# A change to a kernel

A Trainium2 kernel in Tile. Each change is traced through the code before it is run; then its result is given, and at the end why.

## The inputs

From the reference program:

~~~python
D_MODEL = 1024
BATCH = 1
SEQ = 256
DEPTH = 2
HEAD_DIM = 64
FOX_HEADS = 8
FOX_WIDTH = FOX_HEADS * HEAD_DIM
DIFF_HEADS = 4
DIFF_QK_WIDTH = DIFF_HEADS * 2 * HEAD_DIM
DIFF_V_DIM = 2 * HEAD_DIM
DIFF_V_WIDTH = DIFF_HEADS * DIFF_V_DIM
IN_SPLIT_SIZES = (FOX_WIDTH, FOX_WIDTH, FOX_WIDTH, FOX_HEADS, DIFF_QK_WIDTH, DIFF_QK_WIDTH, DIFF_V_WIDTH, D_MODEL, D_MODEL)
IN_SPLIT_POINTS = tuple(int(p) for p in np.cumsum(IN_SPLIT_SIZES)[:-1])
N_IN = int(sum(IN_SPLIT_SIZES))
FOX_V_OFFSET = 2 * FOX_WIDTH
DIFF_V_OFFSET = 3 * FOX_WIDTH + FOX_HEADS + 2 * DIFF_QK_WIDTH
BLOCK_Q = 128
REL_BUCKETS = 32
REL_MAX_DISTANCE = 128
FGATE_BIAS_INIT = 3.0
D_FF = 2816
N_EXPERTS = 8
TOP_K = 2
D_FF_EXPERT = 3584
LN_EPS = 1e-5
SUBLN_EPS = 1e-5
DEEPNORM_ALPHA = (2.0 * DEPTH) ** 0.25
DEEPNORM_BETA = (8.0 * DEPTH) ** -0.25
N_DENSE = (DEPTH + 1) // 2
N_MOE = DEPTH // 2
kernel_name = 'hybrid_fox_diffattn_deepnorm_moe'
~~~

The reference program's inputs, by name, type and shape:

~~~text
x: float32 [1, 256, 1024]
ln_in_g: float32 [1024]
ln_in_b: float32 [1024]
w_in: float32 [2, 1024, 5128]
b_fgate: float32 [2, 8]
lam_q1: float32 [2, 64]
lam_k1: float32 [2, 64]
lam_q2: float32 [2, 64]
lam_k2: float32 [2, 64]
subln_g: float32 [2, 128]
w_branch_fox: float32 [2, 512, 1024]
w_branch_diff: float32 [2, 512, 1024]
w_out: float32 [2, 1024, 1024]
ln_mix_g: float32 [2, 1024]
ln_mix_b: float32 [2, 1024]
rel_bias: float32 [32, 4]
w_ffn_gate_up: float32 [1, 1024, 5632]
w_ffn_down: float32 [1, 2816, 1024]
w_router: float32 [1, 1024, 8]
w_expert_gate_up: float32 [1, 8, 1024, 7168]
w_expert_down: float32 [1, 8, 3584, 1024]
ln_ffn_g: float32 [2, 1024]
ln_ffn_b: float32 [2, 1024]
~~~

## The kernel

This version passes the check below. Parts that the changes do not touch are left out, as marked.

~~~python
import math
from contextlib import ExitStack
import numpy as np
import concourse.bass as bass
from concourse import mybir
F32 = mybir.dt.float32
F32R = mybir.dt.float32r
BF = mybir.dt.bfloat16
I32 = mybir.dt.int32
AF = mybir.ActivationFunctionType
OP = mybir.AluOpType
AX = mybir.AxisListType.X
D = 1024
S = 256
DEPTH = 2
KT = D // 128
FOX = 512
D_FF = 2816
FK = D_FF // 128
NE = 8
FE = 3584
ALPHA = (2.0 * DEPTH) ** 0.25
EPS = 1e-5
# ... lines 24 to 30 stand in the diff
    n = np.maximum(dist, 0)
    large = 16 + (np.log(np.maximum(n, 1) / 16.0) / math.log(8.0) * 16.0).astype(np.int64)
    bucket = np.where(n < 16, n, np.minimum(large, 31))
# ... lines 34 to 40 stand in the diff
    rows[16:24, 3] = 1.0
    rows[24:32, 4] = 1.0
# ... lines 43 to 48 stand in the diff
        self.tc, self.nc, self.a = tc, tc.nc, a
        self.const = ctx.enter_context(tc.tile_pool(name="const", bufs=1))
        self.wp = ctx.enter_context(tc.tile_pool(name="wp", bufs=3))
        self.keep = ctx.enter_context(tc.tile_pool(name="keep", bufs=2))
        self.dram = ctx.enter_context(tc.tile_pool(name="scr", bufs=1, space=bass.MemoryType.DRAM))
        self.ps = ctx.enter_context(tc.tile_pool(name="ps", bufs=2, space=bass.MemoryType.PSUM))
        self.nraw, self.nw = 4, 3
    def bank(self, tag, bufs):
        return self.ps.tile([128, 512], F32, name=tag, tag=tag, bufs=bufs)
    def mm_bank(self):
        return self.bank("mm", 4)
    def tp_bank(self):
        return self.bank("tp", 2)
    def aux_bank(self):
        return self.bank("aux", 2)
    def mm(self, out, lhsT, rhs, start, stop):
        self.nc.tensor.matmul(out, lhsT, rhs, start=start, stop=stop)
    def gran(self, name, dt=F32):
        return self.wk.tile([128, 1024], dt, name=name, tag="g", bufs=self.ng)
    def hgran(self, name, dt=F32):
        return self.keep.tile([128, 1024], dt, name=name, tag="hT", bufs=4)
    def hrow(self, name, dt=F32):
        return self.keep.tile([128, D], dt, name=name, tag="h", bufs=4)
    def piece(self, src):
        nc = self.nc
        A, B = src.shape[1], src.shape[2]
        n = A * B
        raw = self.wp.tile([128, PW], F32, name="raw", tag="raw", bufs=self.nraw)
        nc.sync.dma_start(raw[:, :n].rearrange("p (a b) -> p a b", b=B), src)
        hi = self.wp.tile([128, PW], F32R, name="whi", tag="whi", bufs=self.nw)
        lo = self.wp.tile([128, PW], F32R, name="wlo", tag="wlo", bufs=self.nw)
        nc.scalar.activation(hi[:, :n], raw[:, :n], AF.Copy)
        nc.vector.tensor_sub(lo[:, :n], raw[:, :n], hi[:, :n].bitcast(F32))
        return (hi[:, :n].rearrange("p (a b) -> p a b", b=B),
                lo[:, :n].rearrange("p (a b) -> p a b", b=B))
    def tok(self, out, xT, k0, w, t, c0, c1, first, last):
        wh, wl = w
        n = wh.shape[1]
        xh, xl = xT
        for i in range(n):
            h = xh(k0 + i, t)
            self.mm(out, h, wh[:, i, c0:c1], first and i == 0, False)
            self.mm(out, h, wl[:, i, c0:c1], False, False)
            self.mm(out, xl(k0 + i, t), wh[:, i, c0:c1], False, last and i == n - 1)
    def feat(self, out, xT, k0, w, c0):
        wh, wl = w
# ... lines 95 to 101 left out
    def split(self, hi, lo, src):
        self.nc.scalar.activation(hi, src, AF.Copy)
        self.nc.vector.tensor_sub(lo, src, hi.bitcast(F32))
    def wide(self, name, gran):
        t = {}
        for part in "hl":
            for half in range(2):
                t[part, half] = gran(name + part + str(half), F32R)
        def get(part):
            def f(kt, tt):
                g = t[part, kt // 4]
                c = (kt % 4) * 256
                if tt is None:
                    return g[:, c:c + 256]
                return g[:, c + tt * 128:c + tt * 128 + 128]
            return f
        return t, (get("h"), get("l"))
    def put_T(self, t, src, kt0, tt):
# ... lines 120 to 122 left out
        half = kt0 // 4
# ... lines 124 to 130 left out
        nc.vector.tensor_scalar(yi, v.bitcast(I32), 1, None, op0=OP.logical_shift_right)
        nc.vector.tensor_scalar(yi, yi, -1, 0x5F3759DF, op0=OP.mult, op1=OP.add)
        for _ in range(3):
# ... lines 134 to 149 left out
    def layer_norm(self, r, gb):
# ... lines 151 to 157 left out
        nc.vector.tensor_scalar(ve, mv[:, 1:2], EPS, None, op0=OP.add)
        rstd = self.rsqrt(ve, 1)
        nc.vector.scalar_tensor_tensor(r, r, mv[:, 0:1], gb[0], op0=OP.subtract, op1=OP.mult)
        nc.vector.scalar_tensor_tensor(r, r, rstd, gb[1], op0=OP.mult, op1=OP.add)
        return r
    def setup(self):
        nc, a, c = self.nc, self.a, self.const
        pool = nc.gpsimd
        def pattern(name, shape, dt, base_val, cmp, fill, base, step, mult):
            x = c.tile(shape, dt, name=name)
            pool.memset(x, base_val)
            pool.affine_select(out=x, in_=x, compare_op=cmp, fill=fill, base=base,
                               pattern=[[step, shape[1]]], channel_multiplier=mult)
            return x
        self.ident = pattern("ident", [128, 128], F32, 0.0, OP.not_equal, 1.0, 0, -1, 1)
        anti = pattern("anti", [128, 128], F32, 0.0, OP.not_equal, 1.0, -127, 1, 1)
        self.uo = pattern("uo", [128, 256], F32, 1.0, OP.is_ge, 0.0, 0, 1, -1)
        mask = pattern("mask", [128, 128], F32, 0.0, OP.is_ge, BIG, 0, -1, 1)
        below = pattern("below", [128, 128], F32, 1.0, OP.is_gt, 0.0, 0, 1, -1)
        self.identb = c.tile([128, 128], BF, name="identb")
        nc.vector.tensor_copy(self.identb, self.ident)
        self.antir = c.tile([128, 128], F32R, name="antir")
        nc.vector.tensor_copy(self.antir, anti)
        self.maskb = c.tile([128, 128], BF, name="maskb")
        nc.vector.tensor_copy(self.maskb, mask)
        self.belowb = c.tile([128, 128], BF, name="belowb")
        nc.vector.tensor_copy(self.belowb, below)
        self.onesb = c.tile([128, 128], BF, name="onesb")
        pool.memset(self.onesb, 1.0)
# ... lines 187 to 192 stand in the diff
                           pattern=[[1, 8], [-1, 8]], channel_multiplier=0)
        self.lx = []
        for t in range(2):
# ... lines 196 to 202 stand in the diff
        rel = self.wk.tile([32, 4], F32, name="rel", bufs=1)
        nc.gpsimd.dma_start(rel, a["rel_bias"])
        hot = self.wk.tile([128, 512], F32, name="hot", tag="p", bufs=2)
        nc.gpsimd.dma_start(hot[:32, :384], a["c_band"][0:32])
        far = self.wk.tile([128, 512], F32, name="far", tag="p", bufs=2)
        nc.gpsimd.dma_start(far[:4, :384], a["c_band"][32:36])
        b = self.mm_bank()
        self.mm(b[:4, :384], rel, hot[:32, :384], True, True)
        band = self.wk.tile([128, 512], F32, name="band", tag="pT", bufs=2)
        nc.vector.tensor_add(band[:4, :384], b[:4, :384], far[:4, :384])
        scr = self.dram.tile([4, 384], F32, name="scr")
        nc.gpsimd.dma_start(scr, band[:4, :384])
# ... lines 215 to 222 stand in the diff
        nc, a = self.nc, self.a
        def bc(ap, n, name):
            x = self.wk.tile([128, n], F32, name=name, bufs=1)
            nc.gpsimd.dma_start(x, bass.AP(tensor=ap.tensor, offset=ap.offset, ap=[[0, 128], [1, n]]))
            return x
        lam_init = 0.8 - 0.6 * math.exp(-0.3 * l)
# ... lines 229 to 231 left out
        s2 = self.wk.tile([128, 2], F32, name="lam_s", bufs=1)
        for i in range(2):
            nc.vector.tensor_mul(lam4[2 * i], lam4[2 * i], lam4[2 * i + 1])
            nc.vector.tensor_reduce(s2[:, i:i + 1], lam4[2 * i], axis=AX, op=OP.add)
        nc.scalar.activation(s2, s2, AF.Exp)
        neg = self.wk.tile([128, 1], F32, name="lam_n", bufs=1)
        nc.vector.scalar_tensor_tensor(neg, s2[:, 1:2], -lam_init, s2[:, 0:1], op0=OP.add, op1=OP.subtract)
        nc.vector.tensor_scalar(sub, sub, 1.0 - lam_init, None, op0=OP.mult)
        return bf, neg, sub
    def forget(self, x):
# ... lines 242 to 245 left out
        nc.vector.scalar_tensor_tensor(e, x, -1.0, x, op0=OP.mult, op1=OP.min)
        nc.scalar.activation(e, e, AF.Exp)
        nc.vector.tensor_scalar(u, e, 1.0, None, op0=OP.add)
        nc.scalar.activation(ln, u, AF.Ln)
        nc.vector.tensor_scalar(w, u, -1.0, None, op0=OP.add)
        nc.vector.tensor_sub(w, e, w)
        nc.vector.reciprocal(c, u)
# ... lines 253 to 268 left out
        nc.vector.tensor_scalar(R, chf, r[:, 0:1], r[:, 2:3], op0=OP.mult, op1=OP.add)
        nc.vector.scalar_tensor_tensor(L, cl, r[:, 1:2], R, op0=OP.mult, op1=OP.add)
        nc.vector.tensor_scalar(R, chf, r[:, 3:4], r[:, 5:6], op0=OP.mult, op1=OP.add)
        nc.vector.scalar_tensor_tensor(R, cl, r[:, 4:5], R, op0=OP.mult, op1=OP.add)
        RA = []
        for b in range(2):
            x = self.hrow("cum_RA", F32R).rearrange("p (h k) -> p h k", k=256)
            nc.vector.tensor_tensor(x, R[:, None, :].to_broadcast([128, 4, 256]),
                                    r[:, 6 + 4 * b:10 + 4 * b, None].to_broadcast([128, 4, 256]), op=OP.mult)
            RA.append(x)
        return L, RA
    def softmax(self, b, n, w, tag):
# ... lines 281 to 283 left out
        nc.vector.tensor_reduce(m[:, :n], b3, axis=AX, op=OP.max, negate=True)
# ... lines 285 to 290 left out
    def blocks_T(self, p):
        b = self.tp_bank()
        for i in range(4):
            self.nc.tensor.transpose(b[:, i * 128:(i + 1) * 128], p[:, i * 128:(i + 1) * 128], self.ident)
        pT = self.wk.tile([128, 512], F32, name="pT", tag="pT", bufs=2)
        self.nc.scalar.activation(pT, b, AF.Copy)
        return pT
    def mixer(self, l, xT):
        nc, a, tc = self.nc, self.a, self.tc
        w = a["w_in"][l].rearrange("(k p) n -> p k n", p=128)
# ... lines 301 to 313 stand in the diff
            nc.vector.tensor_add(fg[:, t], vps[t, 1][:, 252:260], bf)
            nc.scalar.activation(v["f", t][:, 0:260], vps[t, 0][:, :260], AF.Copy)
            nc.scalar.activation(v["f", t][:, 260:512], vps[t, 1][:, :252], AF.Copy)
        qk = {}
        def proj(nm, c0, scale):
            qk[nm] = self.gran(nm)
            for i in range(2):
                wpc = self.piece(w[:, :, c0 + 256 * i:c0 + 256 * i + 256])
                b = self.mm_bank()
                for j in range(2):
                    self.feat(b[:, j * 256:(j + 1) * 256], xT, 0, wpc, j * 128)
                nc.scalar.activation(qk[nm][:, i * 512:(i + 1) * 512], b, AF.Copy, scale=scale)
# ... lines 326 to 330 left out
        for i in range(2):
            wpc = self.piece(w[:, 4 * i:4 * i + 4, C_DV:C_DV + 512])
            for t in range(2):
                if i == 0:
                    dps[t] = self.mm_bank()
                self.tok(dps[t], xT, 4 * i, wpc, t, 0, 512, i == 0, i == 1)
        for t in range(2):
            v["d", t] = self.wk.tile([128, 512], F32, name="dv", tag="v", bufs=4)
            nc.scalar.activation(v["d", t], dps[t], AF.Copy)
        proj("dq", C_DQ, 0.125)
        proj("dk", C_DK, 1.0)
        y = [self.gran(f"y{t}") for t in range(2)]
        for t in range(2):
            o = self.mm_bank()
# ... lines 345 to 372 left out
        for t in range(2):
            o = self.mm_bank()
            kw = 128 * (t + 1)
            for g, n in ([(0, 4)] if t == 0 else [(0, 2), (2, 2)]):
# ... lines 377 to 392 left out
                for i in range(n):
                    cs = slice(i * kw, (i + 1) * kw)
# ... lines 395 to 414 left out
        gate = {}
        for nm, c0 in (("a", C_GA), ("b", C_GB)):
            for half in range(2):
                gate[nm, half] = self.gran(f"gate{nm}")
        for i in range(4):
            for nm, c0 in (("a", C_GA), ("b", C_GB)):
                wpc = self.piece(w[:, :, c0 + 256 * i:c0 + 256 * i + 256])
# ... lines 422 to 432 left out
        for i in range(2):
            wpc = [self.piece(wb[j][:, :, 512 * i:512 * i + 512]) for j in range(2)]
            for jp in range(2):
                parts = []
# ... lines 437 to 446 left out
                cs = slice(jp * 512, jp * 512 + 512)
# ... lines 448 to 452 left out
    def residual(self, h, acc, t, gb):
        r = self.hrow("h")
        for hf in range(2):
            cs = slice(hf * 512, hf * 512 + 512)
            self.nc.vector.scalar_tensor_tensor(r[:, cs], h[:, cs], ALPHA, acc[hf], op0=OP.mult, op1=OP.add)
        return self.layer_norm(r, gb)
    def out_norm(self, h, xT, wsrc, nk, per, g, b, together):
        gb = self.gb_load(g, b)
        np_ = nk // per
        ps = {}
        hs = []
# ... lines 464 to 474 left out
        tt, hT = self.wide("hT", self.hgran)
        for t in range(2):
# ... lines 477 to 479 left out
            hs.append(hn)
            for q in range(2):
                self.put_T(tt, hn[:, q * 512:(q + 1) * 512], 4 * q, t)
        return hs, hT
    def ffn(self, xT):
# ... lines 485 to 487 left out
        for i in range(11):
            if i % 2 == 0:
                for part in "hl":
                    hg[part, i // 2] = self.gran("hf" + part, F32R)
            b = []
            for c0 in (256 * i, D_FF + 256 * i):
                wpc = self.piece(w[:, :, c0:c0 + 256])
                bk = self.mm_bank()
                for j in range(2):
                    self.feat(bk[:, j * 256:(j + 1) * 256], xT, 0, wpc, j * 128)
                b.append(bk)
            s = self.wk.tile([128, 512], F32, name="silu", tag="p", bufs=2)
            nc.scalar.activation(s, b[0], AF.Silu)
            nc.vector.tensor_mul(s, s, b[1])
            cs = slice((i % 2) * 512, (i % 2) * 512 + 512)
            self.split(hg["h", i // 2][:, cs], hg["l", i // 2][:, cs], s)
        def get(part):
            def f(kt, t):
                c = (kt % 4) * 256 + t * 128
# ... lines 507 to 519 stand in the diff
            cs = slice(kt * 8, kt * 8 + 8)
            xh, xl = xT[0](kt, None), xT[1](kt, None)
# ... lines 522 to 744 stand in the diff
            self.wk = ctx.enter_context(self.tc.tile_pool(name="dense", bufs=2))
            h, hT = self.dense(stop)
# ... lines 747 to 753 stand in the diff
        nc, a = self.nc, self.a
        x = a["x"][0]
        xs = []
        for t in range(2):
            r = self.hrow("h")
            nc.sync.dma_start(r, x[t * 128:(t + 1) * 128, :])
            xs.append(r)
# ... lines 761 to 764 left out
        tt, hT = self.wide("hT", self.hgran)
        for t in range(2):
            hn = self.layer_norm(xs[t], gb)
            h.append(hn)
# ... lines 769 to 771 left out
        for l in range(DEPTH):
            mT, wo = self.mixer(l, hT)
            h, hT = self.out_norm(h, mT, wo, KT, 2, a["ln_mix_g"][l], a["ln_mix_b"][l], 1)
            if stop == ("mix", l):
                return h, hT
            if l == 0:
                fT = self.ffn(hT)
                wd = a["w_ffn_down"][0].rearrange("(k p) n -> p k n", p=128)
                h, hT = self.out_norm(h, fT, wd, FK, 2, a["ln_ffn_g"][l], a["ln_ffn_b"][l], 8)
                if stop == ("ffn", l):
                    return h, hT
        return h, hT
_INS = ["x", "ln_in_g", "ln_in_b", "w_in", "b_fgate", "lam_q1", "lam_k1", "lam_q2", "lam_k2", "subln_g",
        "w_branch_fox", "w_branch_diff", "w_out", "ln_mix_g", "ln_mix_b", "rel_bias",
        "w_ffn_gate_up", "w_ffn_down", "w_router", "w_expert_gate_up", "w_expert_down",
        "ln_ffn_g", "ln_ffn_b"]
def kernel(**inputs):
# ... lines 789 to 793 left out
    band, rows = constants()
# ... lines 795 to 803 left out
~~~

## The check

Each version is built for the chip and then run in the instruction-level simulator with its race detector on. The run must end, and the outputs must be finite and agree with the reference within bounds. A version can fail by a data race, a semaphore race, a deadlock, NaN or inf, wrong values, a read of memory that it has not written, or a refusal by the build. The simulator fills memory that was never written with NaN and refuses most reads of bytes that still belong to an earlier tile. Tile gives a tile its slot at its first write; tiles of one tag take their slots in the order in which the code first writes them, while other ready work may be reordered; a deadlock over slots is found when the kernel is built. The race detector takes semaphore waits and drains, with what follows from them, as order. Queue order serves between TensorE's matmuls and transposes, except in the row-tile case below; on another engine it does not order a compute instruction's write after an earlier compute instruction's read, whatever the distance. It also counts as data races, when nothing orders them, two engines on one PSUM bank and 32-partition quadrant, reads included; two matmuls from different row tiles of one tiling mode into one bank and quadrant; and two Pool instructions in which different Q7 cores both read or both write the same 16 partitions, the cores being counted from each operand's start partition. A wait on an engine's compute instruction covers its earlier compute instructions. Most reads of SBUF or PSUM bytes last written under another tensor's name are refused, padding included.

## Change 1, to the kernel above

~~~diff
--- before.py
+++ after.py
@@ -24,7 +24,7 @@
 BIG = -1e30
 C_FQ, C_FK, C_FV, C_FG = 0, 512, 1024, 1536
 C_DQ, C_DK, C_DV, C_GA, C_GB = 1544, 2056, 2568, 3080, 4104
-PW = 2080
+PW = 2048
 def constants():
     j = np.arange(384)
     dist = 255 - j
@@ -34,7 +34,7 @@
     band = np.zeros((36, 384), np.float32)
     band[bucket, j] = (dist >= 0).astype(np.float32)
     band[32:36] = np.where(dist >= 0, 0.0, BIG).astype(np.float32)
-    rows = np.zeros((128, 14), np.float32)
+    rows = np.zeros((128, 30), np.float32)
     rows[0:8, 0] = 1.0
     rows[8:16, 1] = 1.0
     rows[16:32, 2] = -1.0
@@ -43,6 +43,8 @@
     rows[0:16, 5] = 1.0
     for r in range(32):
         rows[r, 6 + (r % 2) * 4 + (r % 8) // 2] = 1.0
+    rows[:, 14:22] = [7, 6, 5, 4, 3, 2, 1, 1e5]
+    rows[:, 22:30] = [128, 192, 128, 128, 128, 128, 64, 64]
     return band, rows
 class Body:
     def __init__(self, ctx, tc, a):
@@ -187,6 +189,9 @@
         self.iota = c.tile([128, 128], F32, name="iota")
         pool.iota(self.iota, pattern=[[1, 128]], base=0, channel_multiplier=0,
                   allow_small_or_imprecise_dtypes=True)
+        self.iota2 = c.tile([128, 128], F32, name="iota2")
+        pool.iota(self.iota2, pattern=[[0, 2], [1, 64]], base=0, channel_multiplier=0,
+                  allow_small_or_imprecise_dtypes=True)
         self.tri8 = c.tile([128, 8, 8], F32, name="tri8")
         pool.memset(self.tri8, 1.0)
         pool.affine_select(out=self.tri8, in_=self.tri8, compare_op=OP.is_gt, fill=0.0, base=0,
@@ -196,7 +201,7 @@
             x = c.tile([128, 128], F32, name=f"lx{t}")
             pool.memset(x, 0.0)
             self.lx.append(x)
-        self.rows = c.tile([128, 14], F32, name="rows")
+        self.rows = c.tile([128, 30], F32, name="rows")
         nc.gpsimd.dma_start(self.rows, a["c_rows"])
     def setup_bias(self):
         nc, a, c = self.nc, self.a, self.const
@@ -215,8 +220,8 @@
         full = self.gran("biasf")
         nc.gpsimd.dma_start(full.rearrange("p (h k) -> p h k", k=256),
                             bass.AP(tensor=scr.tensor, offset=scr.offset, ap=[[1, 128], [384, 4], [1, 256]]))
-        hi = c.tile([128, 4, 256], F32R, name="bias_h")
-        lo = c.tile([128, 4, 256], F32R, name="bias_l")
+        hi = self.wk.tile([128, 4, 256], F32R, name="bias_h", bufs=1)
+        lo = self.wk.tile([128, 4, 256], F32R, name="bias_l", bufs=1)
         self.split(hi.rearrange("p h k -> p (h k)"), lo.rearrange("p h k -> p (h k)"), full)
         self.bias = (hi, lo)
     def mixer_small(self, l):
@@ -301,13 +306,13 @@
         bf, lamn, sub = self.mixer_small(l)
         vps = {}
         v = {}
-        for i in range(2):
-            wpc = self.piece(w[:, 4 * i:4 * i + 4, C_FV:C_FV + 520])
+        for i, k0 in enumerate((0, 3, 6)):
+            wpc = self.piece(w[:, k0:min(k0 + 3, KT), C_FV:C_FV + 520])
             for t in range(2):
                 for hf in range(2):
                     if i == 0:
                         vps[t, hf] = self.mm_bank()
-                    self.tok(vps[t, hf][:, :260], xT, 4 * i, wpc, t, hf * 260, hf * 260 + 260, i == 0, i == 1)
+                    self.tok(vps[t, hf][:, :260], xT, k0, wpc, t, hf * 260, hf * 260 + 260, i == 0, i == 2)
         fg = self.wk.tile([128, 2, 8], F32, name="fg", bufs=1)
         for t in range(2):
             v["f", t] = self.wk.tile([128, 512], F32, name="fv", tag="v", bufs=4)
@@ -507,13 +512,16 @@
                 return hg[part, kt // 4][:, c:c + 128]
             return f
         return get("h"), get("l")
-    def route(self, xT):
+    def route(self, xT, h):
         nc, a = self.nc, self.a
-        wr = self.wk.tile([128, 64], F32, name="wr", bufs=1)
+        V = nc.vector
+        def small(name, shape, dt=F32):
+            return self.wk.tile(shape, dt, name=name, bufs=1)
+        wr = small("wr", [128, 64])
         nc.gpsimd.dma_start(wr.rearrange("p (k e) -> p k e", e=8),
                             a["w_router"][0].rearrange("(k p) e -> p k e", p=128))
-        wh = self.wk.tile([128, 64], F32R, name="wrh", bufs=1)
-        wl = self.wk.tile([128, 64], F32R, name="wrl", bufs=1)
+        wh = small("wrh", [128, 64], F32R)
+        wl = small("wrl", [128, 64], F32R)
         self.split(wh, wl, wr)
         b = self.mm_bank()
         for kt in range(KT):
@@ -522,223 +530,357 @@
             self.mm(b[:8, :256], wl[:, cs], xh, kt == 0, False)
             self.mm(b[:8, :256], wh[:, cs], xh, False, False)
             self.mm(b[:8, :256], wh[:, cs], xl, False, kt == KT - 1)
-        lgT = self.wk.tile([8, 256], F32, name="lgT", bufs=1)
-        nc.vector.tensor_copy(lgT, b[:8, :256])
+        lgT = small("lgT", [8, 256])
+        V.tensor_copy(lgT, b[:8, :256])
         tb = self.tp_bank()
         for t in range(2):
             nc.tensor.transpose(tb[:, t * 8:t * 8 + 8], lgT[:, t * 128:(t + 1) * 128], self.ident[:8, :8])
-        lg = self.wk.tile([128, 2, 8], F32, name="lg", bufs=1)
-        nc.vector.tensor_copy(lg.rearrange("p t e -> p (t e)"), tb[:, 0:16])
-        eq = self.wk.tile([128, 2, 64], F32, name="rk_eq", bufs=1)
-        gt = self.wk.tile([128, 2, 64], F32, name="rk_gt", bufs=1)
+        lg = small("lg", [128, 2, 8])
+        V.tensor_copy(lg.rearrange("p t e -> p (t e)"), tb[:, 0:16])
+        eq = small("rk_eq", [128, 2, 64])
+        gt = small("rk_gt", [128, 2, 64])
         for t in range(2):
             lj = lg[:, t, None, :].to_broadcast([128, 8, 8])
             le = lg[:, t, :, None].to_broadcast([128, 8, 8])
-            nc.vector.tensor_tensor(eq[:, t].rearrange("p (e j) -> p e j", j=8), lj, le, op=OP.is_equal)
-            nc.vector.tensor_tensor(gt[:, t].rearrange("p (e j) -> p e j", j=8), lj, le, op=OP.is_gt)
-        nc.vector.tensor_tensor(eq, eq, self.tri8.rearrange("p e j -> p (e j)")[:, None, :].to_broadcast([128, 2, 64]),
-                                op=OP.mult)
-        nc.vector.tensor_add(gt, gt, eq)
-        rank = self.wk.tile([128, 16], F32, name="rank", bufs=1)
-        nc.vector.tensor_reduce(rank, gt.rearrange("p t (e j) -> p (t e) j", j=8), axis=AX, op=OP.add)
-        sel = self.wk.tile([128, 2, 8], F32, name="sel", bufs=1)
-        selb = self.wk.tile([128, 16], BF, name="selb", bufs=1)
-        nc.vector.tensor_scalar(selb, rank, 2.0, None, op0=OP.is_lt)
-        nc.vector.tensor_scalar(sel.rearrange("p t e -> p (t e)"), rank, 2.0, None, op0=OP.is_lt)
+            V.tensor_tensor(eq[:, t].rearrange("p (e j) -> p e j", j=8), lj, le, op=OP.is_equal)
+            V.tensor_tensor(gt[:, t].rearrange("p (e j) -> p e j", j=8), lj, le, op=OP.is_gt)
+        V.tensor_tensor(eq, eq, self.tri8.rearrange("p e j -> p (e j)")[:, None, :].to_broadcast([128, 2, 64]),
+                        op=OP.mult)
+        V.tensor_add(gt, gt, eq)
+        rank = small("rank", [128, 16])
+        V.tensor_reduce(rank, gt.rearrange("p t (e j) -> p (t e) j", j=8), axis=AX, op=OP.add)
+        sel = small("sel", [128, 16])
+        selb = small("selb", [128, 16], BF)
+        V.tensor_scalar(selb, rank, 2.0, None, op0=OP.is_lt)
+        V.tensor_scalar(sel, rank, 2.0, None, op0=OP.is_lt)
         pb = self.tp_bank()
         self.mm(pb[:, 0:8], self.belowb, selb[:, 0:8], True, True)
         self.mm(pb[:, 8:16], self.belowb, selb[:, 8:16], True, False)
         self.mm(pb[:, 8:16], self.onesb, selb[:, 0:8], False, True)
         self.mm(pb[:, 16:24], self.onesb, selb[:, 0:8], True, False)
         self.mm(pb[:, 16:24], self.onesb, selb[:, 8:16], False, True)
-        posm = self.wk.tile([128, 2, 8], F32, name="posm", bufs=1)
-        nc.vector.scalar_tensor_tensor(posm.rearrange("p t e -> p (t e)"), pb[:, 0:16], 1.0,
-                                       sel.rearrange("p t e -> p (t e)"), op0=OP.add, op1=OP.mult)
-        nc.vector.tensor_scalar(posm.rearrange("p t e -> p (t e)"), posm.rearrange("p t e -> p (t e)"), -1.0, None,
-                                op0=OP.add)
-        cm = self.wk.tile([128, 1], F32, name="cmax", bufs=1)
-        nc.vector.tensor_reduce(cm, pb[:, 16:24], axis=AX, op=OP.max)
-        cnt = self.wk.tile([128, 1], I32, name="cnt", bufs=1)
-        nc.vector.tensor_copy(cnt, cm)
-        hot = []
-        for t in range(2):
-            x = self.gran(f"hot{t}", F32R)
-            for q in range(4):
-                nc.vector.tensor_tensor(x[:, q * 256:(q + 1) * 256].rearrange("p (e s) -> p e s", s=128),
-                                        self.iota[:, None, :].to_broadcast([128, 2, 128]),
-                                        posm[:, t, 2 * q:2 * q + 2, None].to_broadcast([128, 2, 128]), op=OP.is_equal)
-            hot.append(x)
-        m = self.wk.tile([128, 2], F32, name="rt_m", bufs=1)
-        nc.vector.tensor_reduce(m, lg, axis=AX, op=OP.max, negate=True)
-        comb = self.wk.tile([128, 2, 8], F32, name="comb", bufs=1)
+        posm = small("posm", [128, 16])
+        V.scalar_tensor_tensor(posm, pb[:, 0:16], 1.0, sel, op0=OP.add, op1=OP.mult)
+        V.tensor_scalar(posm, posm, -1.0, None, op0=OP.add)
+        hot = [self.wk.tile([128, 9, 128], F32, name=f"hot{t}", bufs=1) for t in range(2)]
+        for t in range(2):
+            V.tensor_scalar(hot[t][:, 0], self.iota, posm[:, 8 * t + 7:8 * t + 8], None, op0=OP.is_equal)
+        yield hot
+        m = small("rt_m", [128, 2])
+        V.tensor_reduce(m, lg, axis=AX, op=OP.max, negate=True)
+        comb = small("comb", [128, 2, 8])
         for t in range(2):
             nc.scalar.activation(comb[:, t], lg[:, t], AF.Exp, bias=m[:, t:t + 1])
-        nc.vector.tensor_mul(comb, comb, sel)
-        s = self.wk.tile([128, 2], F32, name="rt_s", bufs=1)
-        nc.vector.tensor_reduce(s, comb, axis=AX, op=OP.add)
-        nc.vector.reciprocal(s, s)
-        nc.vector.tensor_tensor(comb, comb, s[:, :, None].to_broadcast([128, 2, 8]), op=OP.mult)
-        return hot, comb, posm, cnt
+        V.tensor_mul(comb.rearrange("p t e -> p (t e)"), comb.rearrange("p t e -> p (t e)"), sel)
+        s = small("rt_s", [128, 2])
+        V.tensor_reduce(s, comb, axis=AX, op=OP.add)
+        V.reciprocal(s, s)
+        V.tensor_tensor(comb, comb, s[:, :, None].to_broadcast([128, 2, 8]), op=OP.mult)
+        cnt = small("cnt", [128, 8])
+        V.tensor_copy(cnt, pb[:, 16:24])
+        key = small("key", [128, 8])
+        V.scalar_tensor_tensor(key, cnt, 8.0, self.rows[:, 14:22], op0=OP.mult, op1=OP.add)
+        cmp = small("cmp", [128, 8, 8])
+        V.tensor_tensor(cmp, key[:, None, :].to_broadcast([128, 8, 8]),
+                        key[:, :, None].to_broadcast([128, 8, 8]), op=OP.is_gt)
+        place = small("place", [128, 8])
+        V.tensor_reduce(place, cmp, axis=AX, op=OP.add)
+        at = small("at", [128, 8, 8])
+        V.tensor_tensor(at, self.iota[:, 0:8, None].to_broadcast([128, 8, 8]),
+                        place[:, None, :].to_broadcast([128, 8, 8]), op=OP.is_equal)
+        def by_place(name, src):
+            x = small("bp_t", [128, 8, 8])
+            V.tensor_tensor(x, at, src[:, None, :].to_broadcast([128, 8, 8]), op=OP.mult)
+            y = small(name, [128, 8])
+            V.tensor_reduce(y, x, axis=AX, op=OP.add)
+            return y
+        eid = by_place("eid", self.iota[:, 0:8])
+        eidi = small("eidi", [128, 8], I32)
+        V.tensor_copy(eidi, eid)
+        pos = [by_place(f"pos{t}", posm[:, 8 * t:8 * t + 8]) for t in range(2)]
+        gates = [by_place(f"gate{t}", comb[:, t]) for t in range(2)]
+        cnts = by_place("cnts", cnt)
+        over = small("over", [128, 8])
+        V.tensor_sub(over, cnts, self.rows[:, 22:30])
+        overi = small("overi", [128, 8], I32)
+        V.tensor_copy(overi, over)
+        mx = small("omax", [128, 1])
+        V.tensor_reduce(mx, over, axis=AX, op=OP.max)
+        mxi = small("omaxi", [128, 1], I32)
+        V.tensor_copy(mxi, mx)
+        far = small("far", [128, 2])
+        for t in range(2):
+            V.tensor_scalar(far[:, t:t + 1], pos[t][:, 1:2], -128.0, None, op0=OP.add)
+            for r in range(1, 6):
+                V.tensor_scalar(hot[t][:, r], self.iota, pos[t][:, r:r + 1], None, op0=OP.is_equal)
+            for r in range(6, 8):
+                V.tensor_scalar(hot[t][:, r], self.iota2, pos[t][:, r:r + 1], None, op0=OP.is_equal)
+            V.tensor_scalar(hot[t][:, 8], self.iota2, far[:, t:t + 1], None, op0=OP.is_equal)
+        yield eidi, pos, gates, overi, mxi
+    def gather(self, h, hot, idx, packed):
+        w = 64 if packed else 128
+        if packed:
+            x = self.hgran("xp", F32R).rearrange("p (k s) -> p k s", s=128)
+        else:
+            x = [self.hgran("x" + p, F32R) for p in "hl"]
+        for q in range(2):
+            bk = self.mm_bank()
+            for i in range(4):
+                kt = 4 * q + i
+                for t in range(2):
+                    self.mm(bk[:, i * w:(i + 1) * w], h[t][:, kt * 128:(kt + 1) * 128], hot[t][:, idx, :w],
+                            t == 0, t == 1)
+            if packed:
+                ks = slice(4 * q, 4 * q + 4)
+                self.split(x[:, ks, 0:64], x[:, ks, 64:128], bk[:, :256].rearrange("p (k s) -> p k s", s=64))
+            else:
+                cs = slice(q * 512, q * 512 + 512)
+                self.split(x[0][:, cs], x[1][:, cs], bk)
+        if packed:
+            return lambda kt: x[:, kt]
+        return [lambda kt, _, g=g: g[:, kt * 128:(kt + 1) * 128] for g in x]
+    def tile_mm(self, out, packed, x, k0, w, c0, first, last):
+        if not packed:
+            return self.tok(out, x, k0, w, 0, c0, c0 + 512, first, last)
+        n = w[0].shape[1]
+        for i in range(n):
+            for j, part in enumerate(w):
+                self.mm(out, x(k0 + i), part[:, i, c0:c0 + 512], first and i + j == 0, last and i == n - 1 and j == 1)
+    def hidden(self, bks, packed):
+        nc = self.nc
+        if not packed:
+            s = self.wk.tile([128, 512], F32, name="silu", tag="silu", bufs=4)
+            nc.scalar.activation(s, bks[0], AF.Silu)
+            nc.vector.tensor_mul(s, s, bks[1])
+            tb = self.tp_bank()
+            for i in range(4):
+                nc.tensor.transpose(tb[:, i * 128:(i + 1) * 128], s[:, i * 128:(i + 1) * 128], self.ident)
+            h = [self.wk.tile([128, 512], F32R, name="eh", tag="eh", bufs=self.neh) for _ in range(2)]
+            self.split(h[0], h[1], tb)
+            return h
+        sums = []
+        for i in range(2):
+            s = self.wk.tile([64, 512], F32, name="fold", tag="silu", bufs=4)
+            nc.scalar.activation(s, bks[i][64:128], AF.Copy)
+            nc.vector.tensor_add(s, s, bks[i][0:64])
+            sums.append(s)
+        g, u = sums
+        nc.scalar.activation(g, g, AF.Silu)
+        nc.vector.tensor_mul(g, g, u)
+        tb = self.tp_bank()
+        for i in range(4):
+            nc.tensor.transpose(tb[:, i * 64:(i + 1) * 64], g[:, i * 128:(i + 1) * 128], self.ident[:64, :64])
+        h = self.wk.tile([128, 512], F32R, name="eh", tag="eh", bufs=self.neh).rearrange("p (k s) -> p k s", s=128)
+        self.split(h[:, :, 0:64], h[:, :, 64:128], tb[:, :256].rearrange("p (k s) -> p k s", s=64))
+        return h
+    def job(self, wg, wd, tiles, gates, place, hot, acc):
+        nc = self.nc
+        hid = [[] for _ in tiles]
+        dn = {}
+        def up(c):
+            bks = [[] for _ in tiles]
+            for c0 in (512 * c, FE + 512 * c):
+                for i in range(2):
+                    wpc = self.piece(wg(i, c0))
+                    for n, (packed, x, _) in enumerate(tiles):
+                        if i == 0:
+                            bks[n].append(self.mm_bank())
+                        self.tile_mm(bks[n][-1], packed, x(), 4 * i, wpc, 0, i == 0, i == 1)
+            for n, (packed, _, _) in enumerate(tiles):
+                hid[n].append(self.hidden(bks[n], packed))
+            yield
+        def down(i):
+            wpc = self.piece(wd(i))
+            for n, (packed, _, _) in enumerate(tiles):
+                hs = hid[n]
+                if packed:
+                    x = lambda kt: hs[kt // 4][:, kt % 4]
+                else:
+                    x = [lambda kt, _, p=p: hs[kt // 4][p][:, (kt % 4) * 128:(kt % 4) * 128 + 128] for p in range(2)]
+                for hf in range(2):
+                    if i == 0:
+                        dn[n, hf] = self.aux_bank() if n == 0 else self.mm_bank()
+                    self.tile_mm(dn[n, hf], packed, x, 2 * i, wpc, hf * 512, i == 0, i == 13)
+            yield
+        def end():
+            backs, ys = [], []
+            for n, (packed, _, idx) in enumerate(tiles):
+                tb = self.tp_bank()
+                for t in range(2):
+                    nc.tensor.transpose(tb[:, t * 128:(t + 1) * 128], hot[t][:, idx], self.ident)
+                back = self.wk.tile([128, 256], F32R, name="back", bufs=2)
+                nc.scalar.activation(back, tb[:, :256], AF.Copy)
+                backs.append(back)
+                for hf in range(2):
+                    y = [self.wk.tile([128, 512], F32R, name="eh", tag="eh", bufs=self.neh) for _ in range(2)]
+                    self.split(y[0], y[1], dn[n, hf])
+                    ys.append(y)
+            last = 2 * len(tiles) - 1
+            for hf in range(2):
+                for t in range(2):
+                    bk = self.mm_bank()
+                    k = 0
+                    for n in range(len(tiles)):
+                        for part in ys[2 * n + hf]:
+                            self.mm(bk, backs[n][:, t * 128:(t + 1) * 128], part, k == 0, k == last)
+                            k += 1
+                    cs = slice(hf * 512, hf * 512 + 512)
+                    nc.vector.scalar_tensor_tensor(acc[t][:, cs], bk, gates()[t][:, place:place + 1], acc[t][:, cs],
+                                                   op0=OP.mult, op1=OP.add)
+            yield
+        def ups():
+            for c in range(7):
+                yield from up(c)
+        def downs():
+            for i in range(14):
+                yield from down(i)
+            yield from end()
+        return ups(), downs()
     def moe(self, h, xT, g, b):
         nc, a, tc = self.nc, self.a, self.tc
-        hot, comb, posm, cnt = self.route(xT)
         gb = self.gb_load(g, b)
-        parts = []
+        wg = a["w_expert_gate_up"][0]
+        wd = a["w_expert_down"][0]
+        def weights(e):
+            if isinstance(e, int):
+                sg, sd = wg[e], wd[e]
+                sg = sg.rearrange("(k p) n -> p k n", p=128)
+                sd = sd.rearrange("(k p) n -> p k n", p=128)
+            else:
+                sg = wg[bass.ds(e, 1)].rearrange("o (k p) n -> p (o k) n", p=128)
+                sd = wd[bass.ds(e, 1)].rearrange("o (k p) n -> p (o k) n", p=128)
+            return (lambda i, c0: sg[:, 4 * i:4 * i + 4, c0:c0 + 512]), (lambda i: sd[:, 2 * i:2 * i + 2, :])
+        def lazy(idx, packed):
+            box = []
+            def get():
+                if not box:
+                    box.append(self.gather(h, hot, idx, packed))
+                return box[0]
+            return packed, get, idx
+        routing = self.route(xT, h)
+        hot = next(routing)
+        first = lazy(0, False)
+        first[1]()
         acc = []
         for t in range(2):
-            hh = self.gran(f"hh{t}", F32R)
-            hl = self.gran(f"hl{t}", F32R)
-            self.split(hh, hl, h[t])
-            parts.append((hh, hl))
             y = self.hrow(f"acc{t}")
             nc.vector.tensor_scalar(y, h[t], ALPHA, None, op0=OP.mult)
             acc.append(y)
-        wg = a["w_expert_gate_up"][0]
-        wd = a["w_expert_down"][0]
-        for e in range(NE):
-            if e % 2 == 0:
-                xt = {}
-                for part in "hl":
-                    for half in range(2):
-                        xt[part, half] = self.hgran(f"x{part}{half}", F32R)
-                for kp in range(4):
-                    bk = self.mm_bank()
-                    for i in range(2):
-                        kt = 2 * kp + i
-                        n = 0
-                        for t in range(2):
-                            for part in parts[t]:
-                                self.mm(bk[:, i * 256:(i + 1) * 256], part[:, kt * 128:(kt + 1) * 128],
-                                        hot[t][:, e * 128:(e + 2) * 128], n == 0, n == 3)
-                                n += 1
-                    cs = slice((kp % 2) * 512, (kp % 2) * 512 + 512)
-                    self.split(xt["h", kp // 2][:, cs], xt["l", kp // 2][:, cs], bk)
-            off = (e % 2) * 128
-            xg = [(lambda kt, _, part=part: xt[part, kt // 4][:, (kt % 4) * 256 + off:(kt % 4) * 256 + off + 128])
-                  for part in "hl"]
-            wge = wg[e].rearrange("(k p) n -> p k n", p=128)
-            hT = {}
-            for c in range(7):
-                bks = []
-                for c0 in (512 * c, FE + 512 * c):
-                    bk = self.mm_bank()
-                    for i in range(2):
-                        wpc = self.piece(wge[:, 4 * i:4 * i + 4, c0:c0 + 512])
-                        self.tok(bk, xg, 4 * i, wpc, 0, 0, 512, i == 0, i == 1)
-                    bks.append(bk)
-                s = self.wk.tile([128, 512], F32, name="silu", tag="p", bufs=2)
-                nc.scalar.activation(s, bks[0], AF.Silu)
-                nc.vector.tensor_mul(s, s, bks[1])
-                tb = self.tp_bank()
-                for i in range(4):
-                    nc.tensor.transpose(tb[:, i * 128:(i + 1) * 128], s[:, i * 128:(i + 1) * 128], self.ident)
-                for part in "hl":
-                    hT[part, c] = self.wk.tile([128, 512], F32R, name="eh" + part, tag="eh", bufs=14)
-                self.split(hT["h", c], hT["l", c], tb)
-            wde = wd[e].rearrange("(k p) n -> p k n", p=128)
-            dn = [self.aux_bank() for _ in range(2)]
-            hget = [(lambda kt, _, part=part: hT[part, kt // 4][:, (kt % 4) * 128:(kt % 4) * 128 + 128])
-                    for part in "hl"]
-            for i in range(14):
-                wpc = self.piece(wde[:, 2 * i:2 * i + 2, :])
-                for hf in range(2):
-                    self.tok(dn[hf], hget, 2 * i, wpc, 0, hf * 512, hf * 512 + 512, i == 0, i == 13)
-            tb = self.tp_bank()
-            for t in range(2):
-                nc.tensor.transpose(tb[:, t * 128:(t + 1) * 128],
-                                    hot[t][:, e * 128:(e + 1) * 128].bitcast(F32), self.ident)
-            back = self.wk.tile([128, 256], F32R, name="back", tag="back", bufs=2)
-            nc.scalar.activation(back, tb[:, :256], AF.Copy)
-            yh = self.gran("yh", F32R)
-            yl = self.gran("yl", F32R)
-            for hf in range(2):
-                cs = slice(hf * 512, hf * 512 + 512)
-                self.split(yh[:, cs], yl[:, cs], dn[hf])
-            for t in range(2):
-                for hf in range(2):
-                    cs = slice(hf * 512, hf * 512 + 512)
-                    bk = self.mm_bank()
-                    self.mm(bk, back[:, t * 128:(t + 1) * 128], yh[:, cs], True, False)
-                    self.mm(bk, back[:, t * 128:(t + 1) * 128], yl[:, cs], False, True)
-                    nc.vector.scalar_tensor_tensor(acc[t][:, cs], bk, comb[:, t, e:e + 1], acc[t][:, cs],
-                                                   op0=OP.mult, op1=OP.add)
-        self.overflow(h, posm, comb, cnt, acc)
+        late = {}
+        up0, dn0 = self.job(*weights(NE - 1), [first], lambda: late["gates"], 0, hot, acc)
+        next(up0)
+        next(up0)
+        eidi, pos, gates, overi, mxi = next(routing)
+        late["gates"] = gates
+        for _ in up0:
+            pass
+        for _ in dn0:
+            pass
+        eid = {}
+        def make(place, tiles):
+            eid[place] = nc.sync.value_load(eidi[0:1, place:place + 1], min_val=0, max_val=NE - 1)
+            return self.job(*weights(eid[place]), tiles, lambda: gates, place, hot, acc)
+        for place in (2, 3, 4, 5):
+            for part in make(place, [lazy(place, False)]):
+                for _ in part:
+                    pass
+        big = make(1, [lazy(1, False), lazy(8, True)])
+        s1 = make(6, [lazy(6, True)])
+        s2 = make(7, [lazy(7, True)])
+        def merge(x, y, nx, ny):
+            i = j = 0
+            while i < nx or j < ny:
+                if j >= ny or (i < nx and i * ny <= j * nx):
+                    next(x)
+                    i += 1
+                else:
+                    next(y)
+                    j += 1
+            for _ in x:
+                pass
+            for _ in y:
+                pass
+        both = (z for part in s1 for z in part)
+        merge(big[0], both, 7, 22)
+        merge(big[1], s2[0], 15, 7)
+        for _ in s2[1]:
+            pass
+        self.overflow(h, hot, pos, gates, overi, mxi, weights, eid, acc)
         for t in range(2):
             o = self.layer_norm(acc[t], gb)
             nc.sync.dma_start(a["out"][t * 128:(t + 1) * 128, :], o)
-    def overflow(self, h, posm, comb, cnt, acc):
-        nc, a, tc = self.nc, self.a, self.tc
-        n = nc.values_load(cnt[0:1, 0:1], min_val=0, max_val=S) if hasattr(nc, "values_load") else None
-        with tc.If(n > 128):
-            with tc.For_i(0, NE, 1) as ev:
-                col = self.wk.tile([128, 2], F32, name="o_col", bufs=1)
-                cw = self.wk.tile([128, 2], F32, name="o_cw", bufs=1)
+    def overflow(self, h, hots, pos, gates, overi, mxi, weights, eid, acc):
+        nc, tc = self.nc, self.tc
+        n = nc.values_load(mxi[0:1, 0:1], min_val=-S, max_val=S)
+        with tc.If(n > 0):
+            for place, base in ((0, 128), (1, 192), (2, 128), (3, 128), (6, 64), (7, 64)):
+                more = nc.values_load(overi[0:1, place:place + 1], min_val=-S, max_val=S)
+                with tc.If(more > 0):
+                    self.rest(h, pos, gates, weights(NE - 1 if place == 0 else eid[place]), place, base, acc)
+    def rest(self, h, pos, gates, w, place, base, acc):
+        nc = self.nc
+        wg, wd = w
+        col = self.wk.tile([128, 2], F32, name="o_col", bufs=1)
+        hot = []
+        hb = self.tp_bank()
+        for t in range(2):
+            nc.vector.tensor_scalar(col[:, t:t + 1], pos[t][:, place:place + 1], -float(base), None, op0=OP.add)
+            x = self.wk.tile([128, 512], F32, name="o_hot", tag="eh", bufs=self.neh)
+            nc.vector.tensor_scalar(x[:, :128], self.iota, col[:, t:t + 1], None, op0=OP.is_equal)
+            nc.tensor.transpose(hb[:, t * 128:(t + 1) * 128], x[:, :128], self.ident)
+            hot.append(x)
+        back = self.wk.tile([128, 256], F32, name="o_back", tag="back", bufs=2)
+        nc.vector.tensor_copy(back, hb[:, :256])
+        xT = self.hgran("o_xT")
+        for q in range(2):
+            bk = self.mm_bank()
+            for i in range(4):
+                kt = 4 * q + i
                 for t in range(2):
-                    nc.vector.tensor_copy(col[:, t:t + 1], posm[:, t, bass.ds(ev, 1)])
-                    nc.vector.tensor_copy(cw[:, t:t + 1], comb[:, t, bass.ds(ev, 1)])
-                nc.vector.tensor_scalar(col, col, -128.0, None, op0=OP.add)
-                hot = []
-                hb = self.tp_bank()
-                for t in range(2):
-                    x = self.wk.tile([128, 512], F32, name="o_hot", tag="p", bufs=2)
-                    nc.vector.tensor_scalar(x[:, :128], self.iota, col[:, t:t + 1], None, op0=OP.is_equal)
-                    nc.tensor.transpose(hb[:, t * 128:(t + 1) * 128], x[:, :128], self.ident)
-                    hot.append(x)
-                back = self.wk.tile([128, 256], F32, name="o_back", tag="back", bufs=2)
-                nc.vector.tensor_copy(back[:, :256], hb[:, :256])
-                xT = self.hgran("o_xT")
-                for q in range(2):
-                    bk = self.mm_bank()
-                    for i in range(4):
-                        kt = 4 * q + i
-                        for t in range(2):
-                            self.mm(bk[:, i * 128:(i + 1) * 128], h[t][:, kt * 128:(kt + 1) * 128], hot[t][:, :128],
-                                    t == 0, t == 1)
-                    nc.scalar.activation(xT[:, q * 512:(q + 1) * 512], bk, AF.Copy)
-                wge = a["w_expert_gate_up"][0][bass.ds(ev, 1)].rearrange("o (k p) n -> p (o k) n", p=128)
-                wde = a["w_expert_down"][0][bass.ds(ev, 1)].rearrange("o (k p) n -> p (o k) n", p=128)
-                hT = []
-                for c in range(7):
-                    bks = []
-                    for c0 in (512 * c, FE + 512 * c):
-                        bk = self.mm_bank()
-                        for i in range(2):
-                            raw = self.wp.tile([128, PW], F32, name="raw", tag="raw", bufs=self.nraw)
-                            w3 = raw[:, :2048].rearrange("p (a b) -> p a b", b=512)
-                            nc.sync.dma_start(w3, wge[:, 4 * i:4 * i + 4, c0:c0 + 512])
-                            for k in range(4):
-                                kt = 4 * i + k
-                                self.mm(bk, xT[:, kt * 128:(kt + 1) * 128], w3[:, k], kt == 0, kt == KT - 1)
-                        bks.append(bk)
-                    s = self.wk.tile([128, 512], F32, name="silu", tag="p", bufs=2)
-                    nc.scalar.activation(s, bks[0], AF.Silu)
-                    nc.vector.tensor_mul(s, s, bks[1])
-                    tb = self.tp_bank()
-                    for i in range(4):
-                        nc.tensor.transpose(tb[:, i * 128:(i + 1) * 128], s[:, i * 128:(i + 1) * 128], self.ident)
-                    x = self.wk.tile([128, 512], F32, name="o_h", tag="eh", bufs=14)
-                    nc.scalar.activation(x, tb, AF.Copy)
-                    hT.append(x)
-                dn = [self.aux_bank() for _ in range(2)]
-                for i in range(14):
+                    self.mm(bk[:, i * 128:(i + 1) * 128], h[t][:, kt * 128:(kt + 1) * 128], hot[t][:, :128],
+                            t == 0, t == 1)
+            nc.scalar.activation(xT[:, q * 512:(q + 1) * 512], bk, AF.Copy)
+        hT = []
+        for c in range(7):
+            bks = []
+            for c0 in (512 * c, FE + 512 * c):
+                bk = self.mm_bank()
+                for i in range(2):
                     raw = self.wp.tile([128, PW], F32, name="raw", tag="raw", bufs=self.nraw)
-                    w3 = raw[:, :2048].rearrange("p (a b) -> p a b", b=1024)
-                    nc.sync.dma_start(w3, wde[:, 2 * i:2 * i + 2, :])
-                    for k in range(2):
-                        kt = 2 * i + k
-                        for hf in range(2):
-                            self.mm(dn[hf], hT[kt // 4][:, (kt % 4) * 128:(kt % 4) * 128 + 128],
-                                    w3[:, k, hf * 512:hf * 512 + 512], kt == 0, kt == 27)
-                y = self.gran("o_y")
+                    w3 = raw[:, :2048].rearrange("p (a b) -> p a b", b=512)
+                    nc.sync.dma_start(w3, wg(i, c0))
+                    for k in range(4):
+                        kt = 4 * i + k
+                        self.mm(bk, xT[:, kt * 128:(kt + 1) * 128], w3[:, k], kt == 0, kt == KT - 1)
+                bks.append(bk)
+            s = self.wk.tile([128, 512], F32, name="silu", tag="silu", bufs=4)
+            nc.scalar.activation(s, bks[0], AF.Silu)
+            nc.vector.tensor_mul(s, s, bks[1])
+            tb = self.tp_bank()
+            for i in range(4):
+                nc.tensor.transpose(tb[:, i * 128:(i + 1) * 128], s[:, i * 128:(i + 1) * 128], self.ident)
+            x = self.wk.tile([128, 512], F32, name="o_h", tag="eh", bufs=self.neh)
+            nc.scalar.activation(x, tb, AF.Copy)
+            hT.append(x)
+        dn = [self.aux_bank() for _ in range(2)]
+        for i in range(14):
+            raw = self.wp.tile([128, PW], F32, name="raw", tag="raw", bufs=self.nraw)
+            w3 = raw[:, :2048].rearrange("p (a b) -> p a b", b=1024)
+            nc.sync.dma_start(w3, wd(i))
+            for k in range(2):
+                kt = 2 * i + k
                 for hf in range(2):
-                    nc.scalar.activation(y[:, hf * 512:hf * 512 + 512], dn[hf], AF.Copy)
-                for t in range(2):
-                    for hf in range(2):
-                        cs = slice(hf * 512, hf * 512 + 512)
-                        bk = self.mm_bank()
-                        self.mm(bk, back[:, t * 128:(t + 1) * 128], y[:, cs], True, True)
-                        nc.vector.scalar_tensor_tensor(acc[t][:, cs], bk, cw[:, t:t + 1], acc[t][:, cs],
-                                                       op0=OP.mult, op1=OP.add)
+                    self.mm(dn[hf], hT[kt // 4][:, (kt % 4) * 128:(kt % 4) * 128 + 128],
+                            w3[:, k, hf * 512:hf * 512 + 512], kt == 0, kt == 27)
+        for hf in range(2):
+            cs = slice(hf * 512, hf * 512 + 512)
+            y = self.wk.tile([128, 512], F32, name="o_y", tag="eh", bufs=self.neh)
+            nc.scalar.activation(y, dn[hf], AF.Copy)
+            for t in range(2):
+                bk = self.mm_bank()
+                self.mm(bk, back[:, t * 128:(t + 1) * 128], y, True, True)
+                nc.vector.scalar_tensor_tensor(acc[t][:, cs], bk, gates[t][:, place:place + 1], acc[t][:, cs],
+                                               op0=OP.mult, op1=OP.add)
     def run(self, stop=None):
         with ExitStack() as ctx:
             self.ng = 11
@@ -747,7 +889,7 @@
         if stop is not None:
             return h
         with ExitStack() as ctx:
-            self.ng = 8
+            self.neh = 28
             self.wk = ctx.enter_context(self.tc.tile_pool(name="experts", bufs=2))
             self.moe(h, hT, self.a["ln_ffn_g"][1], self.a["ln_ffn_b"][1])
     def dense(self, stop):
~~~

### Trace

1. Hunks in order.
- `PW = 2048`: `raw`, `whi`, `wlo` rows shrink from 8320 to 8192 bytes.
- `rows` grows to 30 columns: tie-breakers in 14:22, capacities in 22:30.
- `iota2` is new in const.
- `bias_h`/`bias_l` move from const to the dense `wk` pool.
- The C_FV projection runs in three pieces.
- `route` becomes a generator with F32 `hot` [128,9,128], place sorting and `eidi`.
- `gather`, `tile_mm`, `hidden`, `job` are new: tags hT (4), mm (4), tp (2), aux (2), eh (28), silu (4), back (2).
- `moe` merges jobs; `overflow`/`rest` use nested `If`.
- `self.neh = 28` replaces `self.ng = 8`.

2. Does every `piece` fit 2048? Fox v: k0=0 and 3 give 3*520=1560, k0=6 gives 2*520=1040. Other printed calls give 8*256, 4*512 or 2*1024, all 2048. Starts fall at `i == 0`, stops at `i == 2`, and contraction tiles 0-2, 3-5, 6-7 cover eight. Closed.

3. Space in the expert phase, bytes per partition.
- wp: 10*8192 = 81920. keep: 8*4096 = 32768. const: 7040 with `iota2` and 128 for `rows`.
- experts: eh 57344, silu 8192, `hot` 9216, back 2048, small tiles about 4516.
- Sum 203044. The limit is about 208 KiB, leaving about 9,800 for `gb_load` and the layer-norm temporaries, whose lines are left out.
- The version before sums the same way to about 201568 (wp 83200, keep 32768, const 14656, granules 32768, p 4096, eh 28672, back 2048, smalls 3360), leaving about 11,300.
- A scale and bias row of 4096 each take 8192; about 1,600 then remain for temporaries. The margin is thin and cannot be fully formed. In the dense pool the bias move is neutral.

4. `self.ng` now stays 11: would an unseen `gran` call allocate 45056 bytes? The old moe held six granules (two `hot`, four parts) throughout and used `yh`, `yl` beside them, which is all eight. A long-lived `gb` there would have left no slot for both. No printed new moe path calls `gran`, so the tag is not created.

5. Sorting. `key` = 8*cnt + {7..1, 1e5}: exact in fp32, distinct, expert 7 always at place 0. `cmp[p,e,j]` is key[j] > key[e]; its sum is the place. `at[p,r,e]` is r == place[e], so `by_place` selects one expert for each place. `eidi` holds exact integers 0..7 and feeds `value_load` on sync. With 512 assignments, place 4 is the fourth largest of seven, at most 128, and place 5 at most 102. Hence omitting 4 and 5 from the overflow list is right; 6 and 7 (at most 85 and 73) are listed with base 64. Place 1 has 128 plus a far tile of 64, base 192. Closed.

6. Packed arithmetic. `x[:, kt]` has high parts in columns 0:64 and low parts in 64:128, so output rows 0:64 are hi·w and 64:128 are lo·w; `for j, part in enumerate(w)` adds both weight parts. `hidden` folds before Silu. After `down` the two halves are still separate; `iota2` makes slots s and s+64 both match, so the transposed `back` adds them. `far` = pos-128 matches 0..63 only for positions 128..191; unselected tokens are -1 or -129. Gather takes `:w` = 64 columns, once. Values agree.

7. Legality of the fold: `nc.scalar.activation(s, bks[i][64:128], AF.Copy)` writes partitions 0-63 from PSUM start 64, a quadrant start. `tensor_add(s, s, bks[i][0:64])` has one PSUM input, which the Trainium skill's PSUM page allows. Transposes of [64,128] use `ident[:64,:64]`, all in row position 0, so no different row tiles share a bank.

8. hT slots: the four `xT` granules end with the router matmuls; `xh`, `xl` take two. At the merge: x1 two, x8 one, x6 one, four in all. x7 is first written after `big[0]` and `s1` are exhausted, so x1's readers have passed. Closed.

9. eh slots, capacity 28. `big` ups: 7*2 + 7*1 = 21; `s1` ups: 7; total 28. Does `s1`'s `end` need more? It comes at j=21; big's seventh step comes when 6*22 <= 7j, j=19. By j=21 all fourteen s1 downs have read its seven tiles, so 21+4 = 25. Second merge: 21+7 = 28 at most; big's `end` takes eight after its 21 were read, beside seven, 15. No shortage.

10. PSUM. A `big` up holds four mm banks (gate and up for two tiles), released in `hidden` before the yield. Meanwhile `s1` downs hold only the two aux banks. In the second merge `dn[1, hf]` hold two mm banks and an `s2` up needs two more. `bks` calls `mm_bank()` before `x()`, but its slot is taken at first write, after the gather's two banks were split: 2+2. tp: `pb` stays live over two `up0` steps and the other slot serves `hidden`; the `cnt` copy of `pb` depends on nothing later. Total 4+2+2 = 8.

11. Generator counts: ups yield 7, downs 14+1 = 15, `both` 22; `merge(big[0], both, 7, 22)` and `(…, 15, 7)` match, so no StopIteration. `late["gates"]` is set before `dn0` runs its `end`.

12. Unwritten reads? `hot[t][:, 0]` is written before the first yield, rows 1-8 before the second, and lazy gathers come later. Packed x and `eh` are written in both halves. `acc` comes from `h`, which keeps two of four `h` slots. Every byte has a writer.

13. `overflow`: `values_load` with negative `min_val` and nested `If`. If the branch were entered with no spare tokens, `hot` would be all zero and the addition zero. `rest` holds two `o_hot`, seven `o_h` and `o_y` tiles, within 28. `weights(eid[place])` uses registers loaded on sync, the queue issuing those DMAs.

14. `pool.iota(self.iota2, pattern=[[0, 2], [1, 64]])` writes a flat [128,128] view: 2*64 = 128 elements agree in count, not in dimensions. The Trainium skill does not say whether that shape is checked; no printed line refuses it.

15. Weighing: no certain fault emerged. Residual risks are the expert-phase space (H), the iota shape and `value_load` (H), and slot shortage (D). The riskiest new access is the 28-slot eh merge, closed by the j=19 count with `self.neh = 28`. The forecast is a pass.

Verdict before the run: it passes the check (chance of passing: 73 in 100).

### Result

The version passed the check.

## Why change 1 passed

A near version deadlocked:

~~~text
DeadlockException: Deadlock detected!
Tile mm_11614 (needed by I-11615, InstMatmult from kernel.py::67) is waiting for a slot of tag 'mm' (without tag= or offset=, a tile's tag is its name) of pool 'ps' (bufs=4); all of that tag's slots are held by mm_11473, mm_11486, mm_11586, mm_11599.
Tile whi_11724 (needed by I-11726, InstActivation from kernel.py::82) is waiting for a slot of tag 'whi' (without tag= or offset=, a tile's tag is its name) of pool 'wp' (bufs=3); all of that tag's slots are held by whi_11610, whi_11625, whi_11709.
[cut]
~~~

From that version to this one:

~~~diff
--- before.py
+++ after.py
@@ -687,8 +687,4 @@
                             bks[n].append(self.mm_bank())
                         self.tile_mm(bks[n][-1], packed, x(), 4 * i, wpc, 0, i == 0, i == 1)
-                    if i == 0:
-                        yield
-                if c0 < FE:
-                    yield
             for n, (packed, _, _) in enumerate(tiles):
                 hid[n].append(self.hidden(bks[n], packed))
@@ -774,4 +770,5 @@
         up0, dn0 = self.job(*weights(NE - 1), [first], lambda: late["gates"], 0, hot, acc)
         next(up0)
+        next(up0)
         eidi, pos, gates, overi, mxi = next(routing)
         late["gates"] = gates
@@ -805,6 +802,6 @@
                 pass
         both = (z for part in s1 for z in part)
-        merge(big[0], both, 28, 43)
-        merge(big[1], s2[0], 15, 28)
+        merge(big[0], both, 7, 22)
+        merge(big[1], s2[0], 15, 7)
         for _ in s2[1]:
             pass
~~~

The weakest place was the `mm` tag, four slots, while two jobs are interleaved. In the second merge `big` keeps `dn[1, hf]` in two `mm` banks across all fourteen `down` steps. An `s2` up needs two more for gate and up, which makes four. In `up` the only `yield` follows `hid[n].append(self.hidden(bks[n], packed))`, so no bank of `bks` is held when the other generator runs. The gather inside `x()` has also drained its banks by then, because each is split before `x()` returns.

The near version yielded inside `up`, after the `i == 0` piece and again between gate and up. A suspended up then kept partly accumulated banks while the other job's matmuls asked for more. Its message shows that: `mm_11614` waits with all four `mm` slots held, and `whi_11724` waits behind three held `whi` pieces. Which tile each `mm` holder was is not named, but the numbers fit the first merge: both pairs of holders lie 13 apart, one bank and the twelve matmuls of an unpacked piece, as the gate and up banks of `big`'s two tiles would; two `dn[1, hf]` would lie 5 apart. There a suspended `big` up can hold four banks while an `s1` up asks for up to two more, six against four.

The deciding rule, that a tile waits for a free slot of its tag, comes from the message; that a deadlock over slots is found at build comes from the check. The counts `7, 22` and `15, 7` match the coarser steps.

On a chip. No chip run of this version is shown, and a pass in the simulator leaves that open.

The trace in hindsight. Step 10 decided it: a `big` up's four `mm` banks are released in `hidden` "before the yield", and in the second merge two held by `dn[1, hf]` and two for an `s2` up make four.

Step 10 is incomplete in "Meanwhile `s1` downs hold only the two aux banks": that is true of the downs, but `both` runs `s1`'s seven ups first, and each takes two `mm` banks, while `end` writes four in turn, each read right after its matmuls. These fall between `big` steps, when `big` holds none, so the conclusion stands. The eh counts 28, 25 and 15 recount correctly.

Steps 3 and 4 rested on left-out lines (`gb_load`, layer-norm temporaries, any unseen `gran`), and step 14 on an unstated shape check. The pass settles the space, the `iota2` shape and `value_load` for the build and simulator. Whether `rest` ran is not shown.

To carry over. When generators sharing a PSUM tag are interleaved, count at every `yield` the banks each one still holds, and add what the other needs before its own next release; if the sum exceeds the tag's `bufs`, the build can deadlock.
